# Staging buffers and job order for preparing the second half's MLP input operands during the first half's up projection

A Trainium2 kernel in Tile, reviewed for correctness before it was run.

## The reference

~~~python
import jax, jax.numpy as jnp
from jax import lax
import numpy as np
D_MODEL = 1024
BATCH = 1
SEQ = 2048
DEPTH = 1
GRID_W = 64
HEAD_DIM = 64
A_HEADS = D_MODEL // (2 * HEAD_DIM)
A_KV_HEADS = A_HEADS // 4
A_WINDOW = 128
A_BLOCK = 128
B_HEADS = D_MODEL // (2 * HEAD_DIM)
B_KH_MAX = 8
B_KW = 16
D_FF = 4 * D_MODEL
EPS = 1e-6
A_WIDTH = A_HEADS * HEAD_DIM
A_KV_WIDTH = A_KV_HEADS * HEAD_DIM
B_WIDTH = B_HEADS * HEAD_DIM
IN_WIDTH = A_WIDTH + 2 * A_KV_WIDTH + 3 * B_WIDTH + 2 * D_MODEL
kernel_name = "hybrid_window_gqa_natten_gated_encoder"
def rms_norm(x, g):
    xf = x.astype(jnp.float32)
    var = jnp.mean(xf * xf, axis=-1, keepdims=True)
    return (xf * lax.rsqrt(var + EPS)).astype(x.dtype) * g
def alibi_slopes(n):
    return 2.0 ** (-8.0 * jnp.arange(1, n + 1, dtype=jnp.float32) / n)
def windowed_gqa(q, k, v, sink):
    b, s, _, d = q.shape
    nb = s // A_BLOCK
    grp = A_HEADS // A_KV_HEADS
    qb = q.reshape(b, nb, A_BLOCK, A_KV_HEADS, grp, d)
    pad = ((0, 0), (A_BLOCK, A_BLOCK), (0, 0), (0, 0))
    kp = jnp.pad(k, pad)
    vp = jnp.pad(v, pad)
    slopes = alibi_slopes(A_HEADS).reshape(A_KV_HEADS, grp)
    sink_f = sink.astype(jnp.float32).reshape(A_KV_HEADS, grp)
    scale = d ** -0.5
    def block(i):
        qi = qb[:, i]
        ki = lax.dynamic_slice_in_dim(kp, i * A_BLOCK, 3 * A_BLOCK, axis=1)
        vi = lax.dynamic_slice_in_dim(vp, i * A_BLOCK, 3 * A_BLOCK, axis=1)
        q_pos = i * A_BLOCK + jnp.arange(A_BLOCK)
        k_pos = (i - 1) * A_BLOCK + jnp.arange(3 * A_BLOCK)
        dist = jnp.abs(q_pos[:, None] - k_pos[None, :])
        valid = (dist <= A_WINDOW) & (k_pos[None, :] >= 0) & (k_pos[None, :] < s)
        sc = jnp.einsum('bqkgd,bskd->bkgqs', qi, ki).astype(jnp.float32) * scale
        sc = sc - slopes[:, :, None, None] * dist.astype(jnp.float32)
        sc = jnp.where(valid, sc, -jnp.inf)
        sink_col = jnp.broadcast_to(sink_f[None, :, :, None, None], sc.shape[:-1] + (1,))
        p = jax.nn.softmax(jnp.concatenate([sc, sink_col], axis=-1), axis=-1)[..., :-1]
        return jnp.einsum('bkgqs,bskd->bqkgd', p.astype(v.dtype), vi)
    out = lax.map(block, jnp.arange(nb))
    return jnp.moveaxis(out, 0, 1).reshape(b, s, A_WIDTH)
def neighborhood_attn(q, k, v, rpb):
    b, s, h, d = q.shape
    rows = s // GRID_W
    kh = min(B_KH_MAX, rows)
    qg = q.reshape(b, rows, GRID_W, h, d)
    kg = k.reshape(b, rows, GRID_W, h, d)
    vg = v.reshape(b, rows, GRID_W, h, d)
    cols = jnp.arange(GRID_W)
    col_start = jnp.clip(cols - B_KW // 2, 0, GRID_W - B_KW)
    col_idx = col_start[:, None] + jnp.arange(B_KW)[None, :]
    dc = col_idx - cols[:, None] + (B_KW - 1)
    rpb_f = rpb.astype(jnp.float32)
    scale = d ** -0.5
    def row(r):
        r0 = jnp.clip(r - kh // 2, 0, rows - kh)
        kr = lax.dynamic_slice_in_dim(kg, r0, kh, axis=1)
        vr = lax.dynamic_slice_in_dim(vg, r0, kh, axis=1)
        kn = kr[:, :, col_idx]
        vn = vr[:, :, col_idx]
        qr = lax.dynamic_index_in_dim(qg, r, axis=1, keepdims=False)
        sc = jnp.einsum('bchd,brckhd->bhcrk', qr, kn).astype(jnp.float32) * scale
        dr = r0 + jnp.arange(kh) - r + (B_KH_MAX - 1)
        bias = rpb_f[:, dr[:, None, None], dc[None, :, :]]
        sc = sc + jnp.transpose(bias, (0, 2, 1, 3))[None]
        p = jax.nn.softmax(sc.reshape(b, h, GRID_W, kh * B_KW), axis=-1)
        p = p.reshape(b, h, GRID_W, kh, B_KW).astype(v.dtype)
        return jnp.einsum('bhcrk,brckhd->bchd', p, vn)
    out = lax.map(row, jnp.arange(rows))
    return jnp.moveaxis(out, 0, 1).reshape(b, s, B_WIDTH)
def setup_inputs(seed: int = 0) -> dict:
    key = jax.random.key(seed)
    ks = jax.random.split(key, 14)
    f32 = jnp.float32
    def nrm(k, shape, scale):
        return jax.random.normal(k, shape, f32) * scale
    return {
        "x": nrm(ks[0], (BATCH, SEQ, D_MODEL), 1.0),
        "norm_mix": 1.0 + nrm(ks[1], (DEPTH, D_MODEL), 0.02),
        "w_in": nrm(ks[2], (DEPTH, D_MODEL, IN_WIDTH), D_MODEL ** -0.5),
        "b_gate": nrm(ks[3], (DEPTH, 2 * D_MODEL), 0.01),
        "sink": nrm(ks[4], (DEPTH, A_HEADS), 0.5),
        "rpb": nrm(ks[5], (DEPTH, B_HEADS, 2 * B_KH_MAX - 1, 2 * B_KW - 1), 0.1),
        "w_proj_a": nrm(ks[6], (DEPTH, A_WIDTH, D_MODEL), A_WIDTH ** -0.5),
        "w_proj_b": nrm(ks[7], (DEPTH, B_WIDTH, D_MODEL), B_WIDTH ** -0.5),
        "w_out": nrm(ks[8], (DEPTH, D_MODEL, D_MODEL), D_MODEL ** -0.5),
        "norm_mlp": 1.0 + nrm(ks[9], (DEPTH, D_MODEL), 0.02),
        "w_up": nrm(ks[10], (DEPTH, D_MODEL, D_FF), D_MODEL ** -0.5),
        "w_down": nrm(ks[11], (DEPTH, D_FF, D_MODEL), D_FF ** -0.5),
        "norm_final": 1.0 + nrm(ks[12], (D_MODEL,), 0.02),
    }
def reference(x, norm_mix, w_in, b_gate, sink, rpb, w_proj_a, w_proj_b, w_out,
              norm_mlp, w_up, w_down, norm_final):
    b, s, _ = x.shape
    sizes = [A_WIDTH, A_KV_WIDTH, A_KV_WIDTH, B_WIDTH, B_WIDTH, B_WIDTH, D_MODEL, D_MODEL]
    offsets = [int(o) for o in np.cumsum(sizes)[:-1]]
    for l in range(DEPTH):
        h = rms_norm(x, norm_mix[l])
        z = h @ w_in[l]
        q_a, k_a, v_a, q_b, k_b, v_b, g_a, g_b = jnp.split(z, offsets, axis=-1)
        y_a = windowed_gqa(q_a.reshape(b, s, A_HEADS, HEAD_DIM),
                           k_a.reshape(b, s, A_KV_HEADS, HEAD_DIM),
                           v_a.reshape(b, s, A_KV_HEADS, HEAD_DIM), sink[l])
        y_b = neighborhood_attn(q_b.reshape(b, s, B_HEADS, HEAD_DIM),
                                k_b.reshape(b, s, B_HEADS, HEAD_DIM),
                                v_b.reshape(b, s, B_HEADS, HEAD_DIM), rpb[l])
        gates = jax.nn.sigmoid((jnp.concatenate([g_a, g_b], axis=-1) + b_gate[l])
                               .astype(jnp.float32)).astype(x.dtype)
        merged = (gates[..., :D_MODEL] * (y_a @ w_proj_a[l])
                  + gates[..., D_MODEL:] * (y_b @ w_proj_b[l]))
        x = x + merged @ w_out[l]
        h2 = rms_norm(x, norm_mlp[l])
        x = x + jnp.square(jax.nn.relu(h2 @ w_up[l])) @ w_down[l]
    return rms_norm(x, norm_final)
_drawn_inputs = setup_inputs
def setup_inputs(seed=0):
    import zlib
    import numpy as np
    out = dict(_drawn_inputs(seed))
    spreads = {}
    factors = {'norm_mix': 8.0,
     'b_gate': 39.19,
     'sink': 8.0,
     'rpb': 6.998,
     'norm_mlp': 9.203,
     'norm_final': 8.252}
    for name, (base, spread) in spreads.items():
        noise = np.random.default_rng([zlib.crc32(name.encode()), seed]).standard_normal(out[name].shape)
        drawn = base * np.exp(spread * noise) if base else spread * noise
        out[name] = __import__('jax').numpy.asarray(drawn.astype(out[name].dtype))
    for name, factor in factors.items():
        out[name] = (out[name] * factor).astype(out[name].dtype)
    return out
~~~

## The kernel before

This version produced NaN or inf:

~~~text
NonfiniteError: h2sum5_11607 has 65536 nan elements, 100%
~~~

Parts that the change does not touch are left out, as marked.

~~~python
from contextlib import ExitStack, nullcontext
import concourse.bass as bass
import concourse.tile as tile
from concourse import mybir
from concourse.masks import make_identity
from concourse._compat import with_exitstack
F32 = mybir.dt.float32
F32R = mybir.dt.float32r
AF = mybir.ActivationFunctionType
ALU = mybir.AluOpType
PSUM = bass.MemoryType.PSUM
DRAM = bass.MemoryType.DRAM
D = 1024
S = 2048
HD = 64
AH = 8
BH = 8
FF = 4096
EPS = 1e-6
P = 128
KC = D // P
NB = 4
BT = 512
ROWS = 32
GW = 64
NEG = -1.0e30
O_QA, O_KA, O_VA, O_QB, O_KB, O_VB, O_GA, O_GB = 0, 512, 640, 768, 1280, 1792, 2304, 3328
B_R0 = [0, 4, 12, 20]
B_NR = [12, 16, 16, 12]
B_C0 = [0, 8, 24, 40]
B_W = [24, 32, 32, 24]
B_USE = [(0, 1), (0, 2), (0, 2), (1, 2), (1, 2), (2, 2), (2, 2), (3, 1)]
T_ROWS = 26
T_RO = 12
T_COFF = [8, 8, 8, 15]
T_W = [24, 32, 32, 24]
JT = [0, 1, 1, 2]
IT = [0, 1, 1, 2]
# ... lines 39 to 74 left out
def encoder_layer(ctx, tc, x, norm_mix, w_in, b_gate, sink, rpb, w_pa, w_pb, w_out,
                  norm_mlp, w_up, w_down, norm_final, dist_a, mask_b, out):
    nc = tc.nc
    V, A, G, PE, SY = nc.vector, nc.scalar, nc.gpsimd, nc.tensor, nc.sync
    def pool(name, side=None, space=None, stack=None):
        kw = {"reuse_waits": "tile"} if space is not DRAM else {}
        if side:
            kw["side"] = side
        if space:
            kw["space"] = space
        return (stack or ctx).enter_context(tc.tile_pool(name=name, bufs=1, **kw))
# ... lines 86 to 92 left out
    def psum(tag, bufs):
        n_ps[0] += 1
        return pps[tag].tile([P, 512], F32, tag=tag, bufs=bufs, name=f"{tag}_{n_ps[0]}")
    n_t = [0]
    def T(pl, shape, dt, tag, bufs):
        n_t[0] += 1
        pl = pl[tag] if isinstance(pl, dict) else pl
        return pl.tile(shape, dt, tag=tag, bufs=bufs, name=f"{tag}_{n_t[0]}")
    ident = cp.tile([P, P], F32, name="ident")
    make_identity(nc, ident)
    g_mix = cp.tile([P, KC], F32, name="g_mix")
    bg = cp.tile([P, 24], F32, name="bg")
    sink_t = cp.tile([P, AH], F32, name="sink_t")
    power = cr.tile([P, 1], F32, name="power")
    G.memset(power, -0.5)
    warm = cp.tile([P, 1], F32, name="warm")
# ... lines 109 to 115 left out
    qs_a = [[dp.tile([P, 4, 8, P], F32, name=f"qs_a{g}{m}") for m in range(2)] for g in range(2)]
    ks_a = [dp.tile([2, P, S // 2], F32, name=f"ks_a{m}") for m in range(2)]
    vs_a = [dp.tile([2, P, 8, P], F32, name=f"vs_a{m}") for m in range(2)]
    qs_b = [dp.tile([2, P, 4, 4, P], F32, name=f"qs_b{t}") for t in range(4)]
    ks_b = [dp.tile([2, P, S], F32, name=f"ks_b{t}") for t in range(4)]
    vs_b = [dp.tile([4 * GW, 4, 512], F32, name=f"vs_b{t}") for t in range(4)]
    h1d = [dp.tile([D, BT], F32, name=f"h1d{b}") for b in range(2)]
    zg = [[dp.tile([D, BT], F32, name=f"zg{b}{n}") for n in range(2)] for b in range(NB)]
    zp = [[dp.tile([P, BT], F32, name=f"zp{b}{f}") for f in range(8)] for b in range(NB)]
    h1s = {n: dp.tile([BT, BT], F32, name=f"h1sum{n}") for n in (5, 6, 7, 4)}
    y_a = [dp.tile([256, S], F32, name=f"y_a{g}") for g in range(2)]
    y_b = [dp.tile([P, S], F32, name=f"y_b{t}") for t in range(4)]
    x2d = [dp.tile([BT, D], F32, name=f"x2d{b}") for b in range(NB)]
    tabs = [dp.tile([BH, T_ROWS * w], F32, name=f"tab{n}") for n, w in enumerate((24, 32, 24))]
# ... lines 130 to 132 left out
    def flush(keep=0, queue=A):
        while len(pending) > keep:
            queue.dma_start(*pending.pop(0))
    def split_weights(raw, hl, eng):
# ... lines 137 to 167 left out
    def rstd_of(pl, t, jp=None, mean=False, small=False, other=None, into=None):
        st = T(pl, [P, 4], F32, "st", 4)
        junk = T(pl if jp is None else jp, [P, 512], mybir.dt.bfloat16 if small else F32, "junk", 1)
        for n in range(2):
            half = t[:, n * 512 : (n + 1) * 512]
            if n and other is not None:
                V.tensor_tensor_reduce(out=other(), in0=half, in1=half, scale=1.0 / D if mean else 1.0, scalar=0.0,
                                       op0=ALU.mult, op1=ALU.add, accum_out=st[:, 1:2])
# ... lines 176 to 221 left out
    PAGE = [P, 4, BT]
# ... lines 223 to 230 left out
    def zbank(pl, bufs=1):
        n_ps[0] += 1
        return pl.tile([P, 512], F32, tag="b", bufs=bufs, name=f"zb_{n_ps[0]}")
# ... lines 234 to 265 left out
    ORDER = (1, 2, 5, 6, 7, 4, 3)
# ... lines 267 to 337 left out
    def is_v(col):
        return col == O_VA or O_VB <= col < O_GA
    def in_result(col, b, src, in_psum):
        if col < O_VB and col != O_VA:
# ... lines 342 to 440 left out
    QUADS = [(O_KA, P), (O_QA, 256), (O_QB, 256), *gate_quads[:2], (O_KB, 256), (O_VB, 256), *gate_quads[2:]]
    SECOND = len(QUADS)
# ... lines 443 to 478 left out
    def operands2():
        while True:
            yield ops2.pop(0)
    quad2 = in_quad(*QUADS[2], operands2(), right)
# ... lines 483 to 534 left out
    def bias_tables():
        rp = rpb[0]
        for n, (w, lo_rel) in enumerate(((24, -8), (32, -8), (24, -15))):
            tb = in_e()[0:BH].rearrange("h a b -> h (a b)")[:, 0 : T_ROWS * w]
            tb3 = tb.rearrange("h (r w) -> h r w", w=w)
            G.memset(tb, 0.0)
            ncol = min(w, 15 - lo_rel + 1)
            first = 15 + lo_rel
            SY.dma_start(tb3[:, T_RO - 7 : T_RO + 8, 0:ncol], rp[:, :, first : first + ncol])
            G.tensor_scalar(tb, tb, 8.0, 1.0, ALU.mult, ALU.mult)
            SY.dma_start(tabs[n], tb)
    wo_d = {n: dp.tile([2, 2, P, 2, BT], F32, name=f"wo_d{n}") for n in range(1, 8)}
    def wo_parts(k, own):
        rows = [own(), own()]
        for p, r in enumerate(rows):
            SY.dma_start(r, w_out[0][(4 * p + k) * P : (4 * p + k + 1) * P, :])
        yield
        b11, b12, b21, b22 = (r[:, j * BT : (j + 1) * BT] for r in rows for j in range(2))
        t1, t3 = (t[:, j * BT : (j + 1) * BT] for t in (own(),) for j in range(2))
        def part(n, src):
            hi = in_c()
# ... lines 556 to 568 left out
        for n, src in ((2, b21), (5, t1), (7, t3), (6, b12), (4, b11)):
            part(n, src)
            yield
    def own():
        return T(xp, [P, D], F32, "xin", 3)
    def h1_sums(k):
        lo, hi = own(), own()
        for t, p in ((lo, 0), (hi, 1)):
            for j in range(2):
# ... lines 578 to 588 left out
    def h1_page(n, src, p=None):
        pages = in_page[n](), in_page[n]()
        for half in range(2):
            t = own().rearrange("p (k c) -> p k c", k=2)
            SY.dma_start(t, src[half * 256 : (half + 1) * 256].rearrange("(k p) t -> p k t", p=P))
            h, l = (halves(page)[half] for page in pages)
# ... lines 595 to 615 left out
    prep = iter(())
    for q in range(2, len(QUADS)):
        if q != SECOND + 1:
            prep = iter(())
        steps, b0 = 1, 0
        if q == 5:
            prep = wo_parts(0, own)
        elif q in (6, 7):
            k = 2 * (q - 6)
            prep, steps = in_turn((h1_sums(k), h1_sums(k + 1))), 2
        elif q == SECOND - 1:
            prep = h1_right(right2)
        elif q == len(QUADS) - 1:
            prep = h1_last(right2)
        elif q >= SECOND and q != SECOND + 1:
            n_wo[0] += 1
            prep = wo_parts(n_wo[0], own)
        if q == SECOND:
            right, b0 = right2, 2
# ... lines 635 to 639 left out
        lf = list(in_left(ws, QUADS[q][1], (1, 2) if q == 2 else (), ORDER if q == 2 else ORDER_3))
        if q + 1 < len(QUADS):
            ws = in_weights(*QUADS[q + 1])
        if q in (3, 4):
            xt = x_tiles(xp, q - 1, 3)
        ops2.extend(lf if q == 2 else ())
        for n, _ in enumerate(quad2 if q == 2 else in_seeded(*QUADS[q], iter(lf), right, b0)):
            for _ in range(steps if q != SECOND or n % 2 else 0):
                next(prep, None)
            if q in (3, 4) and 1 <= n < 3:
# ... lines 650 to 747 left out
    def behind(f=None):
        while lagged:
            lagged.pop(0)()
        if f:
            lagged.append(f)
    def chain(gens):
        for k, g in enumerate(gens):
            if k + 2 < len(gens):
                next(gens[k + 2])
            if 0 < k < len(gens) - 1:
                next(gens[k + 1])
            yield from g
    def drive(units, live, last, ahead=2):
        for u in units:
            next(u)
            live.append(u)
            if len(live) > ahead:
                next(live.pop(0), None)
        while last and live:
            next(live.pop(0), None)
        if last:
            behind()
    def paced(filler, given, total, span, lag, tail=0, last=False):
        while given[0] < total:
            at = given[0] * (span + lag) // (total - tail) - lag
            if at >= len(marks):
                if not last:
                    return
                at = len(marks) - 1
            now[0] = max(at, 0)
            with tc.issue_after(marks[at]) if at >= 0 else nullcontext():
# ... lines 779 to 787 left out
    def gate_tiles(*fs):
# ... lines 789 to 791 left out
        yield
        for b in (3, 2) if len(fs) > 1 else (2, 3):
            for f, hl in zip(fs, hls):
                ps = psum("mm", 1)
                yield from in_chunks(ps, hl, hp[b])
                if f not in zs:
                    zs[f] = T(wp, [P, 2, BT], F32, "z", 4)
                half_tanh(zs[f][:, b - 2], ps, f)
# ... lines 800 to 804 left out
    def y_pages(b0):
        at, n = now[0], 0
        for b in (b0, b0 + 1):
            ypages[b] = [in_page[(6, 3, 1, 2)[b]]() for _ in range(2)]
            for g in range(2):
                h, l = (halves(t)[g] for t in ypages[b])
                SY.dma_start(l.bitcast(F32), y_a[g][:, b * BT : (b + 1) * BT].rearrange("(c p) t -> p c t", p=P))
                with tc.issue_after(casts[min(at + 3 + n + n // 2, len(casts) - 1)]):
                    A.copy(h, l.bitcast(F32))
                    V.tensor_tensor(out=l, in0=l.bitcast(F32), in1=h.bitcast(F32), op=ALU.subtract)
                n += 1
    casts, now, v_loads, q_loads = [], [0], [], []
    def load_z(f, b, i, tied=True):
        z = T(wp, [P, 2, BT], F32, "z", 4)
        u = now[0] // 4 + 2
        with tc.issue_after(v_loads[u]) if tied and u < len(v_loads) else nullcontext():
            for j in range(2):
                SY.dma_start(z[:, j], zg[b + j][0][(f + i) * P : (f + i + 1) * P, :])
        return z
    def proj_tiles(f):
# ... lines 825 to 827 left out
        yield
        z_next = z_next or load_z(f, 0, 0)
        for b in (0, 2):
            for i in range(2):
# ... lines 832 to 943 left out
        for i in range(4):
            n = B_NR[i] * w
            G.tensor_scalar(s[i][:, :n], s[i][:, :n], ri[:, i : i + 1], 0.5, ALU.mult, ALU.mult)
        yield
        po, first = [None], [True]
        def result(pair, kp, pieces, ph, pl):
            if pair == 0:
                flush(queue=SY)
                po[0] = psum("av", 2)
            for c, i0, ni, o in pieces:
                for z, src in enumerate((ph, pl)):
                    PE.matmul(po[0][:, i0 * P : (i0 + ni) * P], v[:kp, c, :],
                              src[:kp, o : o + ni * P], start=first[0], stop=(c == 7 and z == 1),
                              skip_group_check=True)
                    first[0] = False
            if pair < 3:
                return
            at = n_u % 2 * 64
            y = yb[at : at + 64]
            A.copy(y, po[0][64 - at : 128 - at, :])
            V.tensor_tensor(out=y, in0=po[0][at : at + 64, :], in1=y, op=ALU.add)
            put(y_b[t].rearrange("(e d) (i j t) -> e d i j t", e=2, i=4, j=4)[e, :, :, j, :],
                y.rearrange("d (i t) -> d i t", i=4))
        for pair in range(4):
            pt = psum("pt", 2)
            at, pieces = 0, []
            for c in (2 * pair, 2 * pair + 1):
                i0, ni = B_USE[c]
                for i in range(i0, i0 + ni):
                    rr = (4 * c - B_R0[i]) * w
                    last = PE.transpose(pt[:kp, at + (i - i0) * P : at + (i - i0 + 1) * P], s[i][:, rr : rr + kp], ident)
                pieces.append((c, i0, ni, at))
                at += ni * P
            marks.append(last.ins)
            ph = T(bp, [P, 512], F32R, "phb", 3)
            pl = T(bp, [P, 512], F32R, "plb", 3)
            casts.append(A.copy(ph[:kp, :at], pt[:kp, :at]).ins)
            V.tensor_tensor(out=pl[:kp, :at], in0=pt[:kp, :at], in1=ph[:kp, :at].bitcast(F32), op=ALU.subtract)
            if pair == 0:
                pieces.reverse()
            behind(lambda pair=pair, pieces=pieces, ph=ph, pl=pl: result(pair, kp, pieces, ph, pl))
    def all_b():
        order = [(h, j) for h in range(BH) for j in ((0, 3, 1, 2) if h == 0 else range(4))]
        tables = [(h, JT[j]) for h, j in order if j != 2]
        raws = [load_raw(*tables.pop(0))]
        for k_next in load_k(0):
            pass
        for h in range(BH):
            k = k_next
            for n, j in enumerate((0, 3, 1, 2) if h == 0 else range(4)):
                if j != 2:
                    if tables:
                        raws.append(load_raw(*tables.pop(0)))
                    bias = make_bias_b(raws.pop(0), JT[j])
                if n == (2 if h == 0 else 1) and h < BH - 1:
                    pieces = load_k(h + 1)
                if n > (h == 0) and h < BH - 1 or n == 0 and h == 1:
                    k_next = next(pieces)
                u = attn_b(4 * h + n, h, j, k, bias)
                next(u)
                yield u
    def ahead_of(units, n):
        ready = []
        for u in units:
            ready.append(u)
            if len(ready) > n:
                yield ready.pop(0)
        yield from ready
    units = ahead_of(all_b(), 1)
    drive((next(units) for _ in range(15)), live, False)
    given = [0]
    paced(fill, given, 108, 128, 4, 14)
    flush(queue=SY)
    drive(units, live, True)
    flush(queue=SY)
    s_b.close()
    s_y.close()
    s_pg = ExitStack()
    p4 = pools(s_pg, "right", ("yraw",), "m")
    ring_r = ring(s_pg, "pgr", [P, 2, 2, BT], F32R, 4)
    p4.update(pools(s_pg, "right", ("z",), "m"))
    ring_l, y_behind = [None], [None]
    def load_y(m):
        ys = {}
        for j in range(2):
            ys[j] = [ring_r() for _ in range(2)]
            for c in range(4):
                raw = T(p4, [P, BT], F32, "yraw", 4)
                with tc.issue_after(y_behind[0]) if y_behind[0] else nullcontext():
                    SY.dma_start(raw, y_b[c][:, (2 * m + j) * BT : (2 * m + j + 1) * BT])
                t = ys[j][c // 2]
                hc, lc = (t[:, z, c % 2].rearrange("p (r j c) -> p j r c", r=8, j=4) for z in range(2))
                raw = flipped(raw)
                A.copy(hc, raw)
                V.tensor_tensor(out=lc, in0=raw, in1=hc.bitcast(F32), op=ALU.subtract)
            yield ys
    first_y = load_y(0)
    for _ in range(2):
        next_y = next(first_y)
    paced(fill, given, 108, 128, 4, 14, True)
    flush(queue=SY)
    s_h.close()
    s_pp.close()
    pms = [pool(f"pm{i}", space=PSUM) for i in range(8)]
    n_b = [0]
    def bank_at(i):
        n_b[0] += 1
        return pms[i].tile([P, 512], F32, tag="b", bufs=1, name=f"b_{n_b[0]}")
    h2d = [dp.tile([D, BT], F32, name=f"h2d{b}") for b in range(NB)]
    s_wo = ExitStack()
    p4x = pools(s_wo, "left", ("junk", "ht", "xr"), "m")
    s_m = ExitStack()
    ring_l[0] = ring(s_m, "pgl", [P, 2, 2, BT], F32R, 6, "left")
    p4x.update(pools(s_m, "left", ("m0", "m1", "m2", "m3"), "m"))
    p4x["st"] = cp
    with nc.allow_non_contiguous_dma(reason="small per-feature vectors"):
        SY.dma_start(g_mix, norm_mlp[0].rearrange("(k p) -> p k", p=P))
    n_bank = [0]
    def bank():
        n_bank[0] += 1
        return bank_at((n_bank[0] - 1) % 8)
    TWICE = (1, 2, 4)
    ats = [None] + [[dp.tile([P, 2, BT], F32, name=f"at{n}_{k}") for k in range(16 if n not in TWICE else 0)]
                    for n in range(1, 8)]
    at2 = {n: {p: [dp.tile([P, 2, BT], F32, name=f"at{n}_{p}_{k}") for k in range(4)] for p in ORDER_3}
           for n in TWICE}
    s_up = ExitStack()
    up_page, up_rings = {}, {}
    def in_rotation(rings):
        turn = [0]
        def tile(i=None):
            turn[0] += i is None
            return rings[(turn[0] - 1) % len(rings) if i is None else i]()
        return tile
    def up_homes(*tags):
        made = {}
        for t in tags:
            shape, dt, bufs = {"raw": (PAGE, F32, 5), "whla": ([P, 2, 4, 256], F32R, 1), "whlb": ([P, 2, 4, 256], F32R, 2),
                               "S": ([P, 4, 256], F32, 2), "rb": (PAGE, F32, 1), "chunk": ([P, 2, BT], F32, 2),
                               "c": ([P, BT], F32, 11)}.get(t, (PAGE, F32R, 2))
            if t == "raw":
                made[t] = in_rotation([ring(s_up, f"u{t}{i}", shape, dt, 1) for i in range(bufs)])
                continue
            made[t] = ring(s_up, f"u{t}", shape, dt, bufs)
            if t[:2] == "bh":
                up_page[int(t[2])] = made[t]
        up_rings.update(made)
    n_whl = [0]
    def up_whl():
        n_whl[0] += 1
        return (up_rings["whla"] if n_whl[0] % 3 == 1 else up_rings["whlb"])()
    def up_weights(q, behind=None, m=0):
        ws = []
        for p in range(2):
            w = up_rings["raw"]((2 - p if q % 2 else 3 * p) if m or q else 3 + p)
            with tc.issue_after(behind) if behind else nullcontext():
                SY.dma_start(w, w_up[0][p * BT : (p + 1) * BT, q * BT : (q + 1) * BT].rearrange("(k p) f -> p k f", p=P))
            ws.append(w)
        return ws
    def up_left(ws, behind=None):
        out = {}
        for _ in up_left_steps(ws, out, behind):
            pass
        return out
    def up_left_steps(ws, out, behind=None, eng=V):
        a11, a21 = ws[0][:, :, 0:256], ws[0][:, :, 256:512]
        a12, a22 = ws[1][:, :, 0:256], ws[1][:, :, 256:512]
        def parts(src, eng):
            hl = up_whl()
            split(src, hl[:, 0], hl[:, 1], eng)
            return hl
        with tc.issue_after(behind) if behind else nullcontext():
            out[1] = parts(a11, V)
        yield
        s1 = up_rings["S"]()
        with tc.issue_after(behind) if behind else nullcontext():
            add(V, s1, a21, a22)
        out[5] = parts(s1, V)
        yield
        add(eng, a21, a11, a21, ALU.subtract)
        s2 = up_rings["S"]()
        add(eng, s2, a22, a21, ALU.subtract)
        out[6] = parts(s2, eng)
        yield
        out[2] = parts(a12, V)
        yield
        out[7] = parts(a21, V)
        yield
        out[4] = parts(a22, V)
        last_left[0] = rounded[0]
        yield
        add(V, a12, a12, s2, ALU.subtract)
        out[3] = parts(a12, V)
    h2s_d = {n: dp.tile([BT, BT], F32, name=f"h2sum{n}") for n in (5, 6, 7, 4)}
    h2p_d = {n: [dp.tile([BT, BT], F32, name=f"h2part{n}{z}") for z in range(2)] for n in (1, 5)}
    def by_gain(t, k):
        A.activation(t, t, AF.Copy, scale=g_mix[:, k : k + 1])
    def parts_ahead(n, k):
        src = h2d[2] if n == 1 else h2s_d[n]
        def load():
            t = spare()
            SY.dma_start(t[:, 0], src[k * P : (k + 1) * P, :])
            return t
        def work(t):
            lo, hi = t[:, 0], t[:, 1]
            yield
            yield
            if n == 1:
                by_gain(lo, k)
            A.copy(hi.bitcast(F32R), lo)
            V.tensor_tensor(out=lo.bitcast(F32R), in0=lo, in1=hi, op=ALU.subtract)
            for z, c in enumerate((hi, lo)):
                G.dma_start(h2p_d[n][z][k * P : (k + 1) * P, :], c)
        return load, work
    def ahead(k, own):
        def load():
            b = {}
            for p in range(2):
                t = own[:, p].rearrange("p (j c) -> p j c", j=2) if k % 2 == 0 else spare()
                b.update({(p, j): t[:, j] for j in range(2)})
            for j, p in ((0, 0), (1, 0), (1, 1), (0, 1)):
                SY.dma_start(b[p, j], h2d[2 + j][p * BT + k * P : p * BT + (k + 1) * P, :])
            return b
        def work(b):
            t1, t3, t2, t4 = b[0, 0], b[0, 1], b[1, 1], b[1, 0]
            for n, out, x, y in ((5, t1, t3, t1), (7, t3, t2, t3), (6, t2, t2, t1), (4, t4, t4, t2)):
                yield
                if n == 5:
                    for p, j in b:
                        by_gain(b[p, j], 4 * p + k)
                add(V, out, x, y, ALU.subtract)
                G.dma_start(h2s_d[n][k * P : (k + 1) * P, :], out)
        return load, work
    def turn(b, g, own):
        def load():
            t = spare().rearrange("p a c -> p (a c)").rearrange("p (t c) -> p t c", t=4)
            SY.dma_start(t, x2d[2 + b].rearrange("(t p) c -> p t c", p=P)[:, :, g * 256 : (g + 1) * 256])
            return t
        def work(part):
            yield
            yield
            for t in range(4):
                A.activation(part[:, t], part[:, t], AF.Copy, scale=late_rstd(b, t))
            turned_parts(h2d[2 + b], own, [part[:, t] for t in range(4)], g, G)
        return load, work
    spares, n_spare = [], [0]
    def spare():
        if not spares:
            t = up_rings["raw"](4)
            spares.extend((t[:, 0:2], t[:, 2:4]))
        n_spare[0] += 1
        return spares[n_spare[0] // 2 % 2] if n_spare[0] % 2 else up_rings["chunk"]()
    def kept_ahead():
        own = up_rings["rb"]().rearrange("p (a k) c -> p a (k c)", a=2)
        jobs = [turn(b, g, own[:, b]) for g in (0, 2, 1, 3) for b in range(2)]
        jobs += [parts_ahead(1, k) for k in range(4)]
        for k in range(4):
            jobs.append(ahead(k, own))
            if k:
                jobs.append(parts_ahead(5, k - 1))
        jobs.append(parts_ahead(5, 3))
        for _ in range(2):
            yield
        data = []
        for n, (_, work) in enumerate(jobs):
            while len(data) < min(n + 3, len(jobs)) and (len(data) < 19 or n == 18):
                data.append(jobs[len(data)][0]())
            if n == 19:
                for _ in range(2):
                    yield
            yield from work(data[n])
    def late_rstd(b, t):
        n = 16 + 4 * b + t
        return bg[:, n : n + 1]
    page_done = [None]
    def up_right(m):
        right = {}
        def block(b, j, p):
            with tc.issue_after(wo_dma[0]) if not m else nullcontext():
                SY.dma_start(b, h2d[2 * m + j][p * BT : (p + 1) * BT, :].rearrange("(k p) t -> p k t", p=P))
            if m:
                for k in range(4):
                    by_gain(b[:, k], 4 * p + k)
            return b
        def parts(n, src, p=None):
            hi, lo = up_page[n](), up_page[n]()
            if p is None:
                for s, h, l in zip(halves(src), halves(hi), halves(lo)):
                    last = split(s, h, l, V)
            else:
                for k in range(4):
                    scaled(hi[:, k], src[:, k], 4 * p + k)
                    last = scaled_less(lo[:, k], src[:, k], 4 * p + k, hi[:, k].bitcast(F32))
            right[n] = (hi, lo)
            page_done[0] = last
        def gained(t, p):
            for k in range(4):
                by_gain(t[:, k], 4 * p + k)
        def gained_less(out, a, p, c):
            for k in range(4):
                scaled_less(out[:, k], a[:, k], 4 * p + k, c[:, k])
        def made(n, i):
            b = up_rings["raw"](i)
            SY.dma_start(b, h2s_d[n].rearrange("(k p) t -> p k t", p=P))
            return b
        def loaded(n):
            right[n] = up_page[n](), up_page[n]()
            for t, d in zip(right[n], h2p_d[n]):
                SY.dma_start(t.bitcast(F32), d.rearrange("(k p) t -> p k t", p=P))
        if m:
            yield
            loaded(1)
            loaded(5)
            parts(6, made(6, 4))
            yield right
            parts(2, block(up_rings["raw"](2), 0, 1))
            parts(7, made(7, 4))
            parts(4, made(4, 1))
            parts(3, block(up_rings["rb"](), 1, 1))
            return
        b11 = block(up_rings["raw"](0), 0, 0)
        yield
        b12 = block(up_rings["raw"](1), 1, 0)
        t = up_rings["raw"](2)
        for o, x, y in zip(*map(halves, (t, b12, b11))):
            add(V, o, x, y, ALU.subtract)
        parts(1, b11, 0)
        parts(5, t, 0)
        yield
        with tc.issue_after(last_left[0]):
            gained(t, 0)
        yield
        with tc.issue_after(last_left[0]):
            gained(b12, 0)
        yield
        b22 = block(up_rings["raw"](0), 1, 1)
        gained_less(t, b22, 1, t)
        parts(6, t)
        yield right
        b21 = block(up_rings["rb"](), 0, 1)
        parts(2, b21, 1)
        yield right
        gained_less(b12, b22, 1, b12)
        parts(7, b12)
        gained_less(b21, b21, 1, t)
        parts(4, b21)
        yield
        with tc.issue_after(last_square[0]):
            parts(3, b22, 1)
    def squared(c, src=None):
        if src is None:
            A.activation(c, c, AF.Relu)
        else:
            A.activation(by_token(c), by_place(src), AF.Relu)
        last_square[0] = A.activation(c, c, AF.Square).ins
    last_square = [None]
    def last_page(rights):
        for _ in range(2):
            yield
        next(rights, None)
    n_inner = [0]
    def up_quad(m, q, lf, right, spread, each, rest=()):
        x, y, z = [None] * 2, [None] * 2, [None] * 2
        c1, u2, c11, c22 = [None] * 2, [None] * 2, [None] * 2, [None] * 2
        def plus(out, ps, c):
            return add(V, by_token(out), by_place(ps), by_token(c))
        def keep(n, a, c):
            if n not in TWICE:
                G.dma_start(ats[n][2 * q + a][:, m], c)
                return
            if (m, a) != (1, 0):
                keep2(n, {(0, 0): 1, (0, 1): 2, (1, 1): 4}[m, a], c)
            if m == 0:
                return
            if a == 0:
                first[n] = c
                return
            n_inner[0] += 1
            t = up_rings["raw"](4) if n_inner[0] % 2 else up_rings["rb"]()
            for i in range(2):
                (G if q == 7 else SY).dma_start(t[:, i], at2[n][1 + i][q // 2][:, q % 2])
            a11, a12, s1, s2 = (t[:, i] for i in range(4))
            add(V, s1, first[n], c)
            keep2(n, 5, s1)
            add(V, s2, s1, a11, ALU.subtract)
            keep2(n, 6, s2)
            add(V, a11, a11, first[n], ALU.subtract)
            keep2(n, 7, a11)
            add(V, a12, a12, s2, ALU.subtract)
            keep2(n, 3, a12)
        first = {}
        def keep2(n, p, c):
            G.dma_start(at2[n][p][q // 2][:, q % 2], c)
        def kept(ps):
            c = up_rings["c"]()
            return c, A.copy(by_token(c), by_place(ps)).ins
        def sums(a):
            a11, a12, a21, a22 = c11[a], c1[a], u2[a], c22[a]
            s1, s2, s4 = a22, a11, up_rings["c"]()
            if m or q == 7:
                two = up_rings["chunk"]()
                s1, s2 = two[:, 0], two[:, 1]
            add(V, s1, a21, a22)
            keep(5, a, s1)
            add(V, a21, a11, a21, ALU.subtract)
            keep(7, a, a21)
            add(V, s2, s1, a11, ALU.subtract)
            keep(6, a, s2)
            add(V, s4, a12, s2, ALU.subtract)
            keep(3, a, s4)
        seeds = m == 1 and q > 0
        for n in ORDER_3 if seeds else (1, 5, 6, 2, 7, 4, 3):
            hl, (rh, rl) = lf[n], right[n]
            last = None
            for a in range(2):
                if n == 1:
                    x[a] = bank()
                elif n == 5:
                    z[a] = bank()
                elif n == 6 and not seeds:
                    y[a] = bank()
                ps = {1: x, 2: x, 5: z, 3: z, 6: y, 7: y, 4: y}[n][a]
                at = slice(a * P, (a + 1) * P)
                for k in range(4):
                    mm3s(ps, hl[:, 0, k, at], hl[:, 1, k, at], rh[:, k], rl[:, k],
                         k == 0 and n in ((1, 5) if seeds else (1, 5, 6)), k == 3)
                if n == 1 and seeds:
                    y[a] = bank()
                    A.copy(y[a], ps)
                elif n == 5 and seeds:
                    c22[a], _ = kept(ps)
                elif n == 6 and seeds:
                    u2[a], _ = kept(ps)
                elif n == 7 and seeds:
                    plus(c22[a], ps, c22[a])
                    squared(c22[a])
                    keep(4, a, c22[a])
                elif n == 3 and seeds:
                    plus(u2[a], ps, u2[a])
                    squared(u2[a])
                elif n == 4 and seeds:
                    c1[a] = up_rings["c"]()
                    squared(c1[a], ps)
                    keep(2, a, c1[a])
                    sums(a)
                elif n == 1:
                    c1[a] = up_rings["c"]()
                    copied = A.copy(by_token(c1[a]), by_place(ps)).ins
                elif n == 6:
                    u2[a] = up_rings["c"]()
                    last = plus(u2[a], ps, c1[a])
                elif n == 2:
                    c11[a] = up_rings["c"]()
                    squared(c11[a], ps)
                    keep(1, a, c11[a])
                elif n == 7:
                    c22[a] = up_rings["c"]()
                    plus(c22[a], ps, c1[a])
                    last = plus(c22[a], z[a], c22[a])
                    squared(c22[a])
                    keep(4, a, c22[a])
                elif n == 4:
                    last = plus(c1[a], ps, c1[a])
                    squared(c1[a])
                    keep(2, a, c1[a])
                elif n == 3:
                    last = plus(u2[a], ps, u2[a])
                    squared(u2[a])
                    sums(a)
                if n == 1 and a:
                    for _ in range(5 if rest else 0):
                        with tc.issue_after(copied):
                            next(rest, None)
                if last and (a or each):
                    with tc.issue_after(last):
                        next(spread, None)
# ... lines 1420 to 1433 left out
    ORDER_O = (1, 2, 5, 6, 3, 7, 4)
# ... lines 1435 to 1567 left out
    s_wo.close()
    up_homes("bh6", "c", "bh2", "rb", "bh7", "bh4", "chunk", "bh3")
    rights, lf, rest = started
    for _ in range(2):
# ... lines 1572 to 1614 left out
    Y = [r() for r in [ring(s_dn, "Y", [P, BT], F32, 8)] for _ in range(8)]
# ... lines 1616 to 1666 left out
    def twice(n, rs, loads, sums=None):
# ... lines 1668 to 1670 left out
        def right(p, k):
# ... lines 1672 to 1674 left out
            if p == 4:
                add(V, src, b21, t2, ALU.subtract)
            elif not sums and p in (5, 6, 7):
                add(V, src, *{5: (b12, b11), 6: (b22, b11), 7: (b22, b12)}[p], ALU.subtract)
            hl = dwh()
# ... lines 1680 to 1745 left out
    def squares(c, i, j, t):
        if (i, t) not in sums:
            sums[i, t] = st_()
        junk = junk_()
# ... lines 1750 to 1838 left out
_INS = ["x", "norm_mix", "w_in", "b_gate", "sink", "rpb", "w_proj_a", "w_proj_b", "w_out",
        "norm_mlp", "w_up", "w_down", "norm_final"]
_OUTS = [((1, 2048, 1024), "float32")]
def kernel(**inputs):
# ... lines 1843 to 1851 left out
    for name, a in named:
        arrays[f"in_{name}_dram"] = a
        args.append(nc.dram_tensor(f"in_{name}_dram", a.shape, _mybir.dt.from_np(a.dtype), kind="ExternalInput").ap())
    for i, (shape, dtype) in enumerate(_OUTS):
        dt = _mybir.dt.from_np(_np.dtype(dtype))
        args.append(nc.dram_tensor(f"out_{i}_dram", shape, dt, kind="ExternalOutput").ap())
    with _tile.TileContext(nc, schedule_with_timeline_sim=True) as tc:
        encoder_layer(tc, *args)
    r = _run(nc, [arrays], core_ids=[0])
    got = tuple(r.results[0][f"out_{i}_dram"] for i in range(len(_OUTS)))
    return got[0]
~~~

## The change

While the first half of the tokens runs through the up projection, `kept_ahead` prepares the second half in the background. It scales and turns `x2d` into `h2d[2]` and `h2d[3]`, forms the Strassen-style sums in `h2s_d`, and stores the high and low parts of pages 1 and 5 in `h2p_d`. The change runs all four `ahead` jobs before the four `parts_ahead(5, k)` jobs, so that every sum is stored before its load is issued two jobs early. Each call of `spare` now names its staging buffer, either a `chunk` slot or one half of the fifth raw page. This removes the call counter and the special cases at the end of the list.

~~~diff
--- before.py
+++ after.py
@@ -1140,9 +1140,9 @@
         A.activation(t, t, AF.Copy, scale=g_mix[:, k : k + 1])
     def parts_ahead(n, k):
         src = h2d[2] if n == 1 else h2s_d[n]
         def load():
-            t = spare()
+            t = spare(n == 1 and k % 2 or n == 5 and k > 1, k)
             SY.dma_start(t[:, 0], src[k * P : (k + 1) * P, :])
             return t
         def work(t):
             lo, hi = t[:, 0], t[:, 1]
@@ -1158,9 +1158,9 @@
     def ahead(k, own):
         def load():
             b = {}
             for p in range(2):
-                t = own[:, p].rearrange("p (j c) -> p j c", j=2) if k % 2 == 0 else spare()
+                t = own[:, p].rearrange("p (j c) -> p j c", j=2) if k in (0, 3) else spare(k == 2, p)
                 b.update({(p, j): t[:, j] for j in range(2)})
             for j, p in ((0, 0), (1, 0), (1, 1), (0, 1)):
                 SY.dma_start(b[p, j], h2d[2 + j][p * BT + k * P : p * BT + (k + 1) * P, :])
             return b
@@ -1175,9 +1175,9 @@
                 G.dma_start(h2s_d[n][k * P : (k + 1) * P, :], out)
         return load, work
     def turn(b, g, own):
         def load():
-            t = spare().rearrange("p a c -> p (a c)").rearrange("p (t c) -> p t c", t=4)
+            t = spare(b, g).rearrange("p a c -> p (a c)").rearrange("p (t c) -> p t c", t=4)
             SY.dma_start(t, x2d[2 + b].rearrange("(t p) c -> p t c", p=P)[:, :, g * 256 : (g + 1) * 256])
             return t
         def work(part):
             yield
@@ -1185,33 +1185,28 @@
             for t in range(4):
                 A.activation(part[:, t], part[:, t], AF.Copy, scale=late_rstd(b, t))
             turned_parts(h2d[2 + b], own, [part[:, t] for t in range(4)], g, G)
         return load, work
-    spares, n_spare = [], [0]
-    def spare():
+    spares = []
+    def spare(raw, i):
+        if not raw:
+            return up_rings["chunk"]()
         if not spares:
             t = up_rings["raw"](4)
             spares.extend((t[:, 0:2], t[:, 2:4]))
-        n_spare[0] += 1
-        return spares[n_spare[0] // 2 % 2] if n_spare[0] % 2 else up_rings["chunk"]()
+        return spares[i % 2]
     def kept_ahead():
         own = up_rings["rb"]().rearrange("p (a k) c -> p a (k c)", a=2)
         jobs = [turn(b, g, own[:, b]) for g in (0, 2, 1, 3) for b in range(2)]
         jobs += [parts_ahead(1, k) for k in range(4)]
-        for k in range(4):
-            jobs.append(ahead(k, own))
-            if k:
-                jobs.append(parts_ahead(5, k - 1))
-        jobs.append(parts_ahead(5, 3))
+        jobs += [ahead(k, own) for k in range(4)]
+        jobs += [parts_ahead(5, k) for k in range(4)]
         for _ in range(2):
             yield
         data = []
         for n, (_, work) in enumerate(jobs):
-            while len(data) < min(n + 3, len(jobs)) and (len(data) < 19 or n == 18):
+            while len(data) < min(n + 3, len(jobs)):
                 data.append(jobs[len(data)][0]())
-            if n == 19:
-                for _ in range(2):
-                    yield
             yield from work(data[n])
     def late_rstd(b, t):
         n = 16 + 4 * b + t
         return bg[:, n : n + 1]
~~~

## The check

The check is the build for the chip, then a run in the instruction-level simulator with its race detector on. The run must end, and the outputs must be finite and agree with the reference within bounds. The ways it can end:

A. it passes
B. a data race: two accesses to the same memory (SBUF, PSUM or DRAM) that nothing orders, a PSUM bank conflict among them
C. a semaphore race: a wait that different increments can meet, or an increment or clear that is not ordered with a wait and can change what the wait sees
D. deadlock or hang: instructions wait on each other for ever, whether the build finds the cycle, the simulator stops, or the run times out
E. NaN or inf turns up in an output or on the way
F. wrong values: finite, but they differ from the reference by more than the check allows
G. a read of memory that was never written or still holds another tile's data, or an access out of bounds
H. the build refuses the kernel: no space, an operand or instruction that the hardware rules do not allow, or a check of the builder such as low-precision accumulation
I. the chip stops the program with an error

## The review, before the run

**Cause of the old NaN, and whether it is closed.** The loop loads two jobs ahead: `while len(data) < min(n + 3, len(jobs))`. In the old list `ahead(0)` was job 12 and `parts_ahead(5, 0)` was job 14. The read of `h2s_d[5]` was therefore issued before `ahead(0)` had written it. One 128 by 512 block is 65536 elements, which matches the message.

The new list has turns at 0–7, `parts_ahead(1)` at 8–11, `ahead` at 12–15 and `parts_ahead(5)` at 16–19. Job 16 is loaded at n=14, after the work of job 12. Jobs 17, 18 and 19 follow the work of 13, 14 and 15 in the same way. This fault is closed.

**Other DRAM order.** Job 8 reads `h2d[2]` at n=6, after turn g=0. Job 10 loads at n=8 and job 12 at n=10, after all turns. These are safe if `turned_parts` stores group g as 256 feature rows; its body is not shown.

**`chunk`, two slots.** Turns with b=0 are jobs 0, 2, 4, 6, and `parts_ahead(1)` with k=0, 2 are jobs 8 and 10. At most two are outstanding, since the job two places back has finished before the next load. `ahead(1)` takes both slots at n=11, after the work of job 10. Jobs 16 and 17 take one each at n=14 and n=15, after job 13. No slot cycle is visible.

**`rb` (`own`).** `ahead(0)` loads it at n=10, after the turns. `ahead(3)` loads it at n=13, after the work of job 12. Safe.

**The two halves of `raw(4)`.** This is one tile kept for the whole generator, so no new slot protects an older load. Dependency tracking follows code order. It orders a second load after the first, but cannot know that the first load's data is still wanted. Two raw loads with at most one job between them in the pipeline must use different halves.

The turns call `spare(b, g)` with g in (0, 2, 1, 3), and the index is `i % 2`:
- Job 1 (g=0) takes `spares[0]`.
- Job 3 (g=2) takes `spares[0]`.
- Job 5 (g=1) takes `spares[1]`.
- Job 7 (g=3) takes `spares[1]`.

At n=1 the loop loads job 3 and only then runs `work(data[1])`. Job 3's DMA replaces job 1's columns in `spares[0]`. Job 1 then scales the g=2 columns by `late_rstd` in place and stores them as group 0 of `h2d[3]`. Job 3 scales the same bytes a second time and stores them as group 2. Jobs 5 and 7 collide in the same way at n=5.

`parts_ahead(1, k)` goes raw only when `k % 2` is 1, so k=1 and k=3 both get `spares[1]`:
- Job 9 loads at n=7, before the work of job 7, and overwrites the first half of that buffer.
- Job 11 loads at n=9, before the work of job 9. Part 1 of block k=1 is then made from block k=3, and block 3 from the leftover low residue.

The old counter `n_spare[0] // 2 % 2` alternated the halves between successive raw calls and had no such collision. The later raw users are sound: `ahead(2)` loads at n=12, job 18 at n=16 and job 19 at n=17, each after its half's previous work.

**Kind of failure.** All accesses are to one tracked tile and are ordered, so no race is expected. Every byte read has been written, so the values stay finite. The effect covers tokens 1536–2047 in full, plus page 1 of the second half. With `norm_mlp` near 9, the squared MLP term is a large part of the output, so the error is far beyond rounding.

**Other points.** The number of yields falls from 52 to 50, so the generator finishes no later than before. Shapes, dtypes and the operations on each buffer are unchanged. The code that drains the generator is hidden, which leaves some doubt.

The least trustworthy place is `return spares[i % 2]` under the callers' indices.

A 2%, B 2%, C 1%, D 5%, E 4%, F 82%, G 2%, H 1%, I 1%.

Forecast: F

## The result

The version gave wrong values.

~~~text
output 0 (1, 2048, 1024): relative error 7.183e-01 (under 2e-2 is asked for); farthest at (0, 1759, 878): 14.70093059539795 for -34.285465240478516
~~~

## The repair

A later version passed the same check. Against the failing version:

~~~diff
--- before.py
+++ after.py
@@ -1135,19 +1135,19 @@
         add(V, a12, a12, s2, ALU.subtract)
         out[3] = parts(a12, V)
     h2s_d = {n: dp.tile([BT, BT], F32, name=f"h2sum{n}") for n in (5, 6, 7, 4)}
     h2p_d = {n: [dp.tile([BT, BT], F32, name=f"h2part{n}{z}") for z in range(2)] for n in (1, 5)}
     def by_gain(t, k):
         A.activation(t, t, AF.Copy, scale=g_mix[:, k : k + 1])
     def parts_ahead(n, k):
         src = h2d[2] if n == 1 else h2s_d[n]
         def load():
-            t = spare(n == 1 and k % 2 or n == 5 and k > 1, k)
+            t = spare(k % 2 if n == 1 else k > 1, k // 2 if n == 1 else k)
             SY.dma_start(t[:, 0], src[k * P : (k + 1) * P, :])
             return t
         def work(t):
             lo, hi = t[:, 0], t[:, 1]
             yield
             yield
             if n == 1:
                 by_gain(lo, k)
             A.copy(hi.bitcast(F32R), lo)
@@ -1170,19 +1170,19 @@
                 yield
                 if n == 5:
                     for p, j in b:
                         by_gain(b[p, j], 4 * p + k)
                 add(V, out, x, y, ALU.subtract)
                 G.dma_start(h2s_d[n][k * P : (k + 1) * P, :], out)
         return load, work
     def turn(b, g, own):
         def load():
-            t = spare(b, g).rearrange("p a c -> p (a c)").rearrange("p (t c) -> p t c", t=4)
+            t = spare(b, (0, 2, 1, 3).index(g)).rearrange("p a c -> p (a c)").rearrange("p (t c) -> p t c", t=4)
             SY.dma_start(t, x2d[2 + b].rearrange("(t p) c -> p t c", p=P)[:, :, g * 256 : (g + 1) * 256])
             return t
         def work(part):
             yield
             yield
             for t in range(4):
                 A.activation(part[:, t], part[:, t], AF.Copy, scale=late_rstd(b, t))
             turned_parts(h2d[2 + b], own, [part[:, t] for t in range(4)], g, G)
         return load, work
~~~

## Which parts matter

Each of these was run through the same check:

- only the part of the repair at lines 1144 to 1144 (from `t = spare(n == 1 and k % 2 or n == 5 and k > 1, k)`) of the failing version: gave wrong values ("output 0 (1, 2048, 1024): relative error 6.267e-01 (under 2e-2 is asked for); farthest at (0, 2022, 218): -18.724477767944336 for 28.424850463867188")
- only the part of the repair at lines 1179 to 1179 (from `t = spare(b, g).rearrange("p a c -> p (a c)").rearrange("p (t c) -> p `) of the failing version: gave wrong values ("output 0 (1, 2048, 1024): relative error 4.930e-01 (under 2e-2 is asked for); farthest at (0, 1641, 282): -23.02817726135254 for 12.074067115783691")

## Why

The fault is which half of one raw page each job takes. `spare` makes a single tile with `up_rings["raw"](4)`, cuts it into `t[:, 0:2]` and `t[:, 2:4]`, and returns `spares[i % 2]`. `spare` takes no new raw tile after that, so for the raw jobs it is the choice of half that keeps one job's data from the next.

The loop `while len(data) < min(n + 3, len(jobs))` issues the load of job n+2 before `work(data[n])`. A half may therefore be named again only by a job at least three later. The jobs are eight turns (0–7, with g in `(0, 2, 1, 3)` and b alternating), then `parts_ahead(1, k)` as 8–11, `ahead` as 12–15 and `parts_ahead(5, k)` as 16–19.

The turns with b=1 call `spare(b, g)`, so jobs 1, 3, 5 and 7 take halves 0, 0, 1, 1.
- At n=1 the load of job 3 (g=2) replaces job 1's data. Job 1 then scales the g=2 columns by `late_rstd` in place and passes them to `turned_parts` as group 0. Job 3 scales the same bytes again.
- At n=5 jobs 5 and 7 collide in the same way, with g=3 data used for group 1.

In `parts_ahead`, `spare(n == 1 and k % 2 or n == 5 and k > 1, k)` sends k=1 and k=3 of n=1 to half 1.
- At n=7 job 9 loads over the first 512 columns of job 7's half. In the four-way view these are `part[:, 0]` and `part[:, 1]`.
- At n=9 job 11 loads block 3 of `h2d[2]` over job 9's block. Job 9 stores block 3's parts as k=1 and leaves only the low residue in `lo`. Job 11 splits that residue as k=3.

The DMAs and activations that touch the same bytes of this tracked tile are ordered as the code is written, and each byte read was written. No race and no NaN is reported. The wrong `h2d[3]` and the wrong page 1 in `h2p_d` go into the second half's up projection, and the run ends with relative error 7.183e-01. The farthest element is at token 1759.

What the repair changes in effect is the second argument of two calls. `(0, 2, 1, 3).index(g)` gives jobs 1, 3, 5, 7 the halves 0, 1, 0, 1. `k // 2 if n == 1 else k` gives jobs 9 and 11 the halves 0 and 1. Through job 11 each half now comes round every four jobs, and the later raw users (14, 18 and 19) come at least three jobs after the last user of their half, so that user's work stands before the new load in the code. This cures the fault and does not merely quiet the check. The rewritten first argument, `k % 2 if n == 1 else k > 1`, picks the same buffers as before for n=1 and n=5. `ahead` and `parts_ahead(5)` keep their places.

The partial runs show that both lines are needed. With only the line at 1144 repaired, job 9 moves to half 0, and collisions 1/3 and 5/7 remain: 6.267e-01, farthest at token 2022. With only the line at 1179 repaired, 7/9 and 9/11 remain: 4.930e-01, farthest at token 1641.

The evidence does not separate the share of 1/3 from 5/7, nor of 7/9 from 9/11. The body of `turned_parts` is left out, so what each group stores is read from its call. The earlier NaN in `h2sum5` had another cause, a load of `h2s_d[5]` issued before `ahead(0)` wrote it. The new job order removed that.

## On a chip

The chip should compute the same wrong values, because the loads and the work on the same bytes are ordered as the code gives and the second load truly replaces data still wanted. This rests on the code alone; no run on a chip is shown.

## The review in hindsight

The review was right. The deciding step was to list the half for each raw job, "Job 1 (g=0) takes `spares[0]`" and "Job 3 (g=2) takes `spares[0]`", and to set that against the loop: "At n=1 the loop loads job 3 and only then runs `work(data[1])`". It found all four collisions, 1/3, 5/7, 7/9 and 9/11, and the partial runs agree that both call sites were at fault. It also saw why the failure would be finite and without a race.

One point stayed short. It gave the reach as "tokens 1536–2047 in full, plus page 1 of the second half" and did not follow page 1 further. In `up_quad` product 1 seeds `y[a]` or is kept in `c1[a]`, and it also stays in `x[a]`, so a wrong page 1 reaches all four quadrants, tokens 1024–1535 included. This does not alter the forecast.

## What to carry to other kernels

When a call counter is replaced by an index the caller passes, write out the slot for every job in job order and compare the distance between two uses with the prefetch depth. Here loads run two jobs ahead, so a half named again two jobs later was overwritten before its work. With two slots, a loop value taken modulo two alternates only if the loop visits even and odd values in turn; `(0, 2, 1, 3)` and odd k do not. Under Tile, accesses to the same bytes through views of one long-lived tile are ordered as the code is written, so such a collision need not give a race report; here it showed only as finite wrong values.
